# A change to a kernel

A Trainium2 kernel in raw Bass. Each change is traced through the code before it is run; then its result is given, and at the end why.

## The inputs

From the reference program:

~~~python
D_MODEL = 1024
BATCH = 1
SEQ = 256
DEPTH = 2
PLE_DIM = 256
FOX_HEADS = 8
FOX_HEAD_DIM = 64
FOX_WIDTH = FOX_HEADS * FOX_HEAD_DIM
Q_BLOCK = 128
POOL_WINDOWS = (2, 4, 8, 16)
POOL_GROUPS = 4
POOL_GROUP_DIM = 128
POOL_WIDTH = POOL_GROUPS * POOL_GROUP_DIM
GDN_HEADS = 4
GDN_HEAD_DIM = 128
GDN_WIDTH = GDN_HEADS * GDN_HEAD_DIM
GDN_CONV = 4
GDN_CHUNK = 64
N_BRANCHES = 3
IN_SPLITS = (3 * FOX_WIDTH, FOX_HEADS, POOL_WIDTH, 3 * GDN_WIDTH, GDN_HEADS, GDN_HEADS, GDN_WIDTH, N_BRANCHES * D_MODEL)
IN_WIDTH = sum(IN_SPLITS)
PEER_HEADS = 8
PEER_KEYS = 128
PEER_N_EXPERTS = PEER_KEYS * PEER_KEYS
PEER_QUERY_DIM = 256
PEER_HALF = PEER_QUERY_DIM // 2
PEER_TOPK = 16
PEER_TOKEN_BLOCK = 128
DEEPNORM_ALPHA = (2 * DEPTH) ** 0.25
DEEPNORM_BETA = (8 * DEPTH) ** -0.25
LN_EPS = 1e-5
RMS_EPS = 1e-6
L2_EPS = 1e-6
kernel_name = "hybrid_fox_pool_gdn_peer_deepnorm"
_drawn_inputs = setup_inputs
def setup_inputs(seed: int = 0) -> dict:
    key = jax.random.key(seed)
    ks = jax.random.split(key, 26)
    f32 = jnp.float32
    nrm = lambda k, shape, s: jax.random.normal(k, shape, f32) * s
    dt = jnp.exp(jax.random.uniform(ks[9], (DEPTH, GDN_HEADS), f32, math.log(1e-3), math.log(1e-1)))
    return {
        "x": nrm(ks[0], (BATCH, SEQ, D_MODEL), 1.0),
        "p": nrm(ks[1], (DEPTH, BATCH, SEQ, PLE_DIM), 1.0),
        "w_in": nrm(ks[2], (DEPTH, D_MODEL, IN_WIDTH), D_MODEL ** -0.5),
        "fox_fb": 3.0 + nrm(ks[3], (DEPTH, FOX_HEADS), 0.5),
        "pool_w": nrm(ks[4], (DEPTH, POOL_GROUPS, POOL_GROUP_DIM, POOL_GROUP_DIM), POOL_GROUP_DIM ** -0.5),
        "pool_scale": 1.0 + nrm(ks[5], (DEPTH, POOL_WIDTH), 0.1),
        "gdn_conv": nrm(ks[6], (DEPTH, GDN_CONV, 1, 3 * GDN_WIDTH), GDN_CONV ** -0.5),
        "gdn_a_log": jnp.log(jax.random.uniform(ks[7], (DEPTH, GDN_HEADS), f32, 1.0, 16.0)),
        "gdn_dt_bias": dt + jnp.log(-jnp.expm1(-dt)),
        "gdn_norm": 1.0 + nrm(ks[8], (DEPTH, GDN_HEAD_DIM), 0.05),
        "w_branch": nrm(ks[10], (DEPTH, N_BRANCHES, FOX_WIDTH, D_MODEL), FOX_WIDTH ** -0.5),
        "w_out": nrm(ks[11], (DEPTH, D_MODEL, D_MODEL), D_MODEL ** -0.5 * DEEPNORM_BETA),
        "ln1_g": 1.0 + nrm(ks[12], (DEPTH, D_MODEL), 0.05),
        "ln1_b": nrm(ks[13], (DEPTH, D_MODEL), 0.02),
        "peer_wq": nrm(ks[14], (DEPTH, D_MODEL, PEER_HEADS * PEER_QUERY_DIM), D_MODEL ** -0.5),
        "peer_k1": nrm(ks[15], (DEPTH, PEER_HEADS, PEER_KEYS, PEER_HALF), PEER_HALF ** -0.5),
        "peer_k2": nrm(ks[16], (DEPTH, PEER_HEADS, PEER_KEYS, PEER_HALF), PEER_HALF ** -0.5),
        "peer_u": nrm(ks[17], (DEPTH, PEER_N_EXPERTS, D_MODEL), D_MODEL ** -0.5),
        "peer_v": nrm(ks[18], (DEPTH, PEER_N_EXPERTS, D_MODEL), DEEPNORM_BETA),
        "ple_gate": nrm(ks[19], (DEPTH, D_MODEL, D_MODEL), D_MODEL ** -0.5),
        "ple_proj": nrm(ks[20], (DEPTH, PLE_DIM, D_MODEL), PLE_DIM ** -0.5 * DEEPNORM_BETA),
        "ln2_g": 1.0 + nrm(ks[21], (DEPTH, D_MODEL), 0.05),
        "ln2_b": nrm(ks[22], (DEPTH, D_MODEL), 0.02),
    }
def setup_inputs(seed=0):
    import zlib
    import numpy as np
    out = dict(_drawn_inputs(seed))
    spreads = {}
    factors = {}
    for name, (base, spread) in spreads.items():
        noise = np.random.default_rng([zlib.crc32(name.encode()), seed]).standard_normal(out[name].shape)
        drawn = base * np.exp(spread * noise) if base else spread * noise
        out[name] = __import__('jax').numpy.asarray(drawn.astype(out[name].dtype))
    for name, factor in factors.items():
        out[name] = (out[name] * factor).astype(out[name].dtype)
    return out
~~~

## The kernel

This version passes the check below. Parts that the changes do not touch are left out, as marked.

~~~python
import itertools
from contextlib import ExitStack
import numpy as np
import concourse.bass as bass
from concourse import mybir
F32 = mybir.dt.float32
F32R = mybir.dt.float32r
U32 = mybir.dt.uint32
ALU = mybir.AluOpType
ACT = mybir.ActivationFunctionType
AX_X = mybir.AxisListType.X
P = 128
D = 1024
KT = D // P
T = 256
NB = T // P
DEPTH = 2
PLE = 256
FH, FD = 8, 64
GH, GD = 4, 128
# ... lines 21 to 24 left out
EH, KEYS, TOPK = 8, 128, 16
NE = KEYS * KEYS
# ... lines 27 to 30 left out
CAND_RUNS = ((0, 1, 16), (1, 1, 8), (2, 1, 5), (3, 1, 4), (4, 1, 3), (5, 3, 2), (8, 8, 1))
NCAND = sum(n * w for _, n, w in CAND_RUNS)
# ... lines 33 to 38 left out
C_BAND = C_LEV + LEVELS * CHUNK
C_IOTA = C_BAND + 3 * 4 * P
C_SIGN = C_IOTA + 64
NCONST = C_SIGN + 16
# ... lines 43 to 45 left out
Q_PW = Q_WS + KT * 16
Q_PT = Q_PW + 512
NPARAM = Q_PT + 2 * T
# ... lines 49 to 55 stand in the diff
    s += [("smallT",), ("pool", 0), ("pool", 1), ("small", 0), ("small", 1), ("softplus",)]
    s += [("gdn", 0, 0), ("gdn", 0, 1), ("cum", 0), ("cum", 1), ("cumT",)]
# ... lines 58 to 74 left out
    def br(n):
        return [[("br", n, c, b) for b in range(2)] for c in range(2)]
    chain = []
    for lev in range(1, LEVELS):
        chain.append([("y", lev, c) for c in range(2)])
        chain.append([(k, lev, c) for k in (("ty", "uy") if lev < LEVELS - 1 else ("uy",)) for c in range(2)])
# ... lines 81 to 88 left out
    for i in range(max(len(chain), len(fill))):
        s += chain[i] if i < len(chain) else []
        s += fill[i] if i < len(fill) else []
# ... lines 92 to 115 stand in the diff
def group_list():
    g = []
    for kind in ("pool", "gdn0", "gdn1", "gdn2", "z", "fq", "fk", "fv"):
        if kind in ("fq", "fk"):
            g.append(([(kind, 0), (kind, 1)], True, [None, (kind, 0), None, (kind, 1)]))
        elif kind[:3] == "gdn":
            st = [("gdn", int(kind[3]), p) for p in range(2)]
# ... lines 123 to 125 left out
    for kind, n in (("gate", 0), ("gate", 1), ("br", 0), ("br", 1), ("gate", 2), ("br", 2)):
        if kind == "gate":
            g += [([(kind, n, c, 0), (kind, n, c, 1)], True, [None, None, None, (kind, n, c, 1)]) for c in range(2)]
# ... lines 129 to 142 stand in the diff
PIECES = [(i, j) for i, g in enumerate(GROUPS) for j in range(len(g[2]))]
# ... lines 144 to 150 stand in the diff
        late = st[len(st) // 2] if lo else st[0]
        for j, step in enumerate((st[0], st[0], late, late)):
            at.setdefault(step, []).append((b, j))
    return at
def put_splits(at, step, places):
    for j, at_step in enumerate(places):
# ... lines 157 to 182 stand in the diff
        def sb(name, cols, dt=F32):
            return ctx.enter_context(nc.sbuf_tensor(name, [P, cols], dt))
        def sem(name):
            return ctx.enter_context(nc.semaphore(name))
        cst = sb("cst", NCONST)
# ... lines 188 to 199 left out
        hT = hidden_r.rearrange("p (i k t) -> p i k t", i=2, k=KT)
# ... lines 201 to 219 left out
        lt, att, Um = (at(7168 + 1024 * i, 512).rearrange("p (b n) -> p b n", b=2) for i in range(3))
# ... lines 221 to 232 left out
        DT = at(20492, 512).rearrange("p (b n) -> p b n", b=2)
        osq = at(20492, 512)
# ... lines 235 to 240 stand in the diff
        scs = scs_flat.rearrange("p (b l n) -> p b l n", b=2, l=16)
        sl = at(14336, 256).rearrange("p (s n) -> p s n", s=2)
        tv = at(14592, 32).rearrange("p (s k) -> p s k", s=2)
        tif = at(14624, 32).rearrange("p (s k) -> p s k", s=2)
        cand, candi = at(14656, NCAND), at(14720, NCAND)
        top, posf, idxf, texp = (at(14784 + 16 * i, 16) for i in range(4))
        eq = at(14848, TOPK * NCAND).rearrange("p (k c) -> p k c", k=TOPK)
# ... lines 248 to 250 left out
        posu = sb("posu", TOPK, U32)
        idxu = sb("idxu", NB * RANKS, U32)
# ... lines 253 to 271 left out
        psum = ctx.enter_context(nc.psum_tensor("psum", [P, NBANK, 512], F32))
# ... lines 273 to 278 left out
        after = cst[:, C_AFTER:C_AFTER + P]
# ... lines 280 to 289 left out
        def over(ap, n):
            return ap.unsqueeze(2).broadcast_to([ap.shape[0], ap.shape[1], n])
        def each(ap, n):
            return ap.unsqueeze(1).broadcast_to([ap.shape[0], n, ap.shape[1]])
        ident_in, consts_in, consts_back, out_sent = sem("ident_in"), sem("consts_in"), sem("consts_back"), sem("out_sent")
        x_in = [sem(f"x_in{b}") for b in range(NB)]
        params_in, ln_in = sem("params_in"), sem("ln_in")
        piece_in = [sem(f"piece_in{i}") for i in range(RAWS)]
        piece_used, w_hi_ready = sem("piece_used"), sem("w_hi_ready")
        w_lo_ready, pool_lo_ready = sem("w_lo_ready"), sem("pool_lo_ready")
        act_hi_ready, small_hi_ready, small_lo_ready = (sem(n) for n in ("act_hi_ready", "small_hi_ready", "small_lo_ready"))
        bank_filled = [sem(f"bank_filled{i}") for i in range(NBANK)]
        bank_drained = [sem(f"bank_drained{i}") for i in range(NBANK)]
        dve_step, act_step = sem("dve_step"), sem("act_step")
        sp_neg, sp_exp, sp_one, sp_ln, logs_ready = (sem(n) for n in ("sp_neg", "sp_exp", "sp_one", "sp_ln", "logs_ready"))
        ecum_ready, dt_ready, conv_ready, silu_ready = (sem(n) for n in ("ecum_ready", "dt_ready", "conv_ready", "silu_ready"))
        sq_ready, ss_ready, rs_ready = (sem(n) for n in ("sq_ready", "ss_ready", "rs_ready"))
        u_init, x1_ready, x_ready = (sem(n) for n in ("u_init", "x1_ready", "x_ready"))
        fmax_ready, fexp_ready = sem("fmax_ready"), sem("fexp_ready")
# ... lines 309 to 315 stand in the diff
        dot_ready, dot_used, diag_ready, row_used = (sem(n) for n in ("dot_ready", "dot_used", "diag_ready", "row_used"))
        acc_filled, acc_drained, base_ready = sem("acc_filled"), sem("acc_drained"), sem("base_ready")
# ... lines 318 to 322 left out
        def filled(L, step):
            b, use = place(L, step)
            return bank_filled[b], use + 1
        def drained(L, step):
            b, use = place(L, step)
            return bank_drained[b], use + 1
# ... lines 329 to 344 left out
        def lo_ready(L, piece):
            if piece in POOL_LO:
                return pool_lo_ready, L * len(POOL_LO) + POOL_LO.index(piece) + 1
            return w_lo_ready, L * len(DVE_LO) + DVE_LO.index(piece) + 1
        def split_at(L, step):
# ... lines 350 to 361 stand in the diff
                return [brT[:, 0, i, 2 * step[1]:2 * step[1] + 2, :] for i in range(2)]
            b = step[1]
            return [brT[:, 1 if kind == "foT" else 0, i, :, b * P:(b + 1) * P] for i in range(2)]
        block = ctx.enter_context(nc.Block())
        @block.sync
        def _(sp):
            sp.dma_start(cst[:, C_ID:C_ID + P], consts[:, C_ID:C_ID + P]).then_inc(ident_in, 16)
# ... lines 369 to 383 left out
        def _(pool):
# ... lines 385 to 387 left out
            for L in range(DEPTH):
                for step in STEPS:
# ... lines 390 to 398 left out
                    if step == ("at", 1):
                        pool.wait_ge(cum_out, 16 * (L + 1))
                        pool.wait_ge(*filled(L, ("t4", 3, 1)))
# ... lines 402 to 404 left out
                        pool.dma_start(ckeys, every.broadcast_to([P, FH, T])).then_inc(ckeys_in, 16)
                        pool.wait_ge(cdiag_in, 16 * (L + 1))
                        nc.gpsimd.tensor_tensor(cdiag, cdiag, each(cmask, FH), ALU.add).then_inc(cmask_added, 1)
                        pool.wait_ge(ckeys_in, 16 * (L + 1))
                        nc.gpsimd.tensor_tensor(ckeys[:, :, P:T], ckeys[:, :, P:T], each(cmask, FH), ALU.add).then_inc(cmask_added, 1)
                    if kind == "y" and step[2] and step[1] < LEVELS - 1:
                        pool.wait_ge(*dense_consts(L))
                        for c in range(2):
# ... lines 413 to 420 stand in the diff
                    if step == ("select", 0):
                        pool.wait_ge(h1_ready, NB * (L + 1))
                        pool.dma_start(lnr[:, :], lnrows[L, 1]).then_inc(ln_in, 16)
# ... lines 424 to 432 stand in the diff
                        if n == RANKS - 1 and L + 1 < DEPTH:
                            pool.wait_ge(*filled(L, ("pp", 1, 1)))
                            pool.dma_start(par[:, :], params[L + 1]).then_inc(params_in, 16)
                    if kind == "experts":
                        b = step[1]
                        n0 = (L * NB + b) * RANKS
                        with pool.Fori(0, EH) as r:
# ... lines 440 to 447 stand in the diff
                                    pool.wait_ge(idx_staged, r * 2 + (L * 2 * EH + i // RING + 1))
                                    pool.nop(nofuse=True)
                                nc.gpsimd.indirect_dma_start(
                                    slots[i % RING][:, :], None, experts[:, :],
                                    bass.IndirectOffsetOnAxis(stage[:, i:i + 1], 0)).then_inc(slot_in[i % RING], 16)
                    if kind == "ln2" and step[1] == 1 and L + 1 < DEPTH:
                        pool.wait_ge(acc_filled, NB * (L + 1))
                        pool.dma_start(cst[:, C_DMASK:C_DMASK + 2 * D], consts[:, C_DMASK:C_DMASK + 2 * D]).then_inc(consts_back, 16)
                        pool.wait_ge(h2_ready, NB * (L + 1))
                        pool.dma_start(lnr[:, :], lnrows[L + 1, 0]).then_inc(ln_in, 16)
        @block.tensor
        def _(pe):
            mm, tp = nc.tensor.matmul, nc.tensor.transpose
            pe.wait_ge(ident_in, 16)
            def split(L, g, j):
                n = split_number(L, (g, j))
                pe.wait_ge(*lo_ready(L, (g, j)))
                return w_hi[:, n % HIS, :], w_lo[:, raw_slot(L, (g, j)), :]
            def whole(L, g, j):
                pe.wait_ge(*loaded(L, (g, j)))
                return raw[:, raw_slot(L, (g, j)), :]
            def read(L, g, j, last):
                if GROUPS[g][2][j] is None:
                    last.then_inc(piece_used, 1)
            def mm3(dst, left, right, start, stop):
                mm(dst, left[0], right[0], start=start, stop=False)
                mm(dst, left[0], right[1], start=False, stop=False)
                return mm(dst, left[1], right[0], start=False, stop=stop)
            def token_major(L, g, pieces, src, blocks, kt, uses):
                for j in pieces:
                    w = split(L, g, j)
                    for ps, b in blocks:
                        for i in range(2):
                            k = 2 * (j - pieces[0]) + i
                            last = mm3(ps, [src[:, i2, k, b * P:(b + 1) * P] for i2 in range(2)], [x[:, i * 512:(i + 1) * 512] for x in w], k == 0, k == kt - 1)
                        if j == pieces[-1]:
                            ends[b] = last
# ... lines 485 to 497 stand in the diff
                for k in range(KT):
                    last = mm3(ps[:, i * T:(i + 1) * T], [x[:, k * P:(k + 1) * P] for x in w], [hT[:, i2, k, :] for i2 in range(2)], k == 0, k == KT - 1)
                read(L, g, j, last)
                return last
# ... lines 502 to 512 left out
            for L in range(DEPTH):
                for step in STEPS:
# ... lines 515 to 531 left out
                    if kind == "experts":
# ... lines 533 to 538 left out
                        def weigh(r, i, ends):
                            pe.wait_ge(diag_ready, r * TOPK + (n0 + i + 2))
# ... lines 541 to 549 left out
                        pe.wait_ge(acc_filled, L * NB + b + 1)
                        pe.sem_inc(row_used, 1)
                        continue
# ... lines 553 to 559 stand in the diff
                        blocks = []
                        for b in range(2):
                            bk, use = place(L, ("pg", c, b))
                            if j == 0:
                                pe.wait_ge(bank_drained[bk], use)
                            blocks.append((psum[:, bk, :], b))
                        gate_piece(L, c, j, blocks)
                        if j == 3:
                            for b in range(2):
                                ends[b].then_inc(bank_filled[place(L, ("pg", c, b))[0]], 1)
# ... lines 570 to 572 left out
                    bk, use = place(L, step)
# ... lines 574 to 600 left out
                    elif kind == "smallT":
                        pe.wait_ge(small_lo_ready, L + 1)
                        for b in range(2):
                            for q in range(2):
                                pe.wait_ge(*drained(L, ("hT", b, q)))
# ... lines 606 to 611 left out
                    elif kind in ("pool", "z", "fv", "gate"):
                        token_major(L, g, range(4), hT, blocks, KT, True)
                    elif kind == "wq0":
                        for q in range(2):
# ... lines 616 to 622 stand in the diff
                        b = step[1]
                        pe.wait_ge(logs_ready, L + 1)
# ... lines 625 to 801 left out
        def _(act):
            AC = nc.scalar.activation
            links = [0]
            def link(ins, r=None):
                links[0] += 1
                ins.then_inc(act_step, 1)
                act.wait_ge(act_step, links[0] if r is None else r * ROW_LINKS + links[0])
                if r is not None:
                    act.nop(nofuse=True)
# ... lines 811 to 822 left out
            act.sem_inc(dot_used, TOPK)
            for L in range(DEPTH):
                for step in STEPS:
# ... lines 826 to 828 left out
                    if step == ("hT", 0, 0):
                        act.wait_ge(params_in, 16 * (L + 1))
                        AC(w_small[:, 0, :], par[:, Q_WS:Q_WS + KT * 16], ACT.Copy).then_inc(small_hi_ready, 1)
                    if L == 0 and step == ("smallT",):
                        for piece in first_group(0):
                            split_hi(*piece)
                    if step == ("ln2", 0):
                        for piece in first_group(L + 1):
# ... lines 837 to 842 stand in the diff
                        act.wait_ge(sp_neg, L + 1)
                        AC(spe, spz, ACT.Exp).then_inc(sp_exp, 1)
# ... lines 845 to 861 left out
                    if kind == "texp":
                        act.wait_ge(top_ready, L * 2 * EH + step[1] + 1)
                        AC(texp, texp, ACT.Exp).then_inc(texp_ready, 1)
                        continue
                    if kind == "row":
                        _, r, i = step
                        n = r * TOPK + i
                        n0, g0 = L * NB * RANKS, L * NB * EH
                        if i == 0:
                            act.wait_ge(wts_ready, g0 + r + 1)
                        act.wait_ge(dot_ready, n0 + n + 1)
                        AC(gel[:, i:i + 1], dots[:, i:i + 1], ACT.Gelu).then_inc(dot_used, 1)
                        act.wait_ge(dot_used, n0 + n + 1 + TOPK)
# ... lines 875 to 882 stand in the diff
                        n0 = (L * NB + step[1]) * RANKS
                        g0 = (L * NB + step[1]) * EH
                        b = step[1]
                        def head(r, beside, looped=True):
                            act.wait_ge(wts_ready, r + (g0 + 1))
                            act.nop(nofuse=True)
                            AC(wst[:, :], wts[:, bass.ds(r * TOPK + b * RANKS, TOPK)], ACT.Copy).then_inc(wts_staged, 1)
                            act.wait_ge(wts_staged, r + (L * EH + 1))
                            act.nop(nofuse=True)
                            for i in range(TOPK):
                                act.wait_ge(dot_ready, r * TOPK + (n0 + i + 1))
# ... lines 894 to 901 left out
                                if i == 12 and beside == "select":
                                    act.wait_ge(top_ready, r + (g0 + AHEAD + 1))
                                    act.nop(nofuse=True)
                                    AC(texp, texp, ACT.Exp).then_inc(texp_ready, 1)
# ... lines 906 to 913 left out
                        head(EH - 2, "norm", False)
                        head(EH - 1, None, False)
                        continue
# ... lines 917 to 923 stand in the diff
                        act.wait_ge(*drained(L, step))
                        AC(ecum[:, b, :], cpos[:, b, :], ACT.Exp).then_inc(ecum_ready, 1)
                        continue
# ... lines 927 to 1005 left out
                    elif kind == "pt":
                        _, b, hp = step
                        w = 2 * (b + 1) * P
                        last = AC(fP[:, hp % 2, 0:w], ps[:, 0:w], ACT.Copy)
                    elif kind == "gate":
                        _, n, c, b = step
# ... lines 1012 to 1017 stand in the diff
                    elif kind == "wq":
                        k = 2 * step[2]
                        last = AC(qpT[:, k:k + 2, :], ps.rearrange("p (k t) -> p k t", k=2), ACT.Copy)
# ... lines 1021 to 1029 left out
                    last.then_inc(done, 1)
# ... lines 1031 to 1035 left out
        def _(dve):
            TT, TS, STT, CP = nc.vector.tensor_tensor, nc.vector.tensor_scalar, nc.vector.scalar_tensor_tensor, nc.vector.tensor_copy
            links = [0]
            def link(ins, r=None):
                links[0] += 1
                ins.then_inc(dve_step, 1)
# ... lines 1042 to 1047 stand in the diff
                    last = nc.vector.max(tv[:, s, 0:8], sl[:, s, :])
                link(last, r)
# ... lines 1050 to 1069 left out
                for a, n, w in CAND_RUNS:
                    for dst, src in ((cand, tv), (candi, tif)):
                        o_ = dst[:, col:col + n * w].rearrange("p (n w) -> p n w", n=n)
                        last = TT(o_, over(src[:, 0, a:a + n], w), each(src[:, 1, 0:w], n), ALU.add)
                    col += n * w
# ... lines 1075 to 1097 stand in the diff
                link(nc.vector.tensor_reduce(tsum[:, :], texp, AX_X, ALU.add), r)
                link(nc.vector.reciprocal(trec[:, :], tsum[:, :]), r)
                TS(wts[:, bass.ds(g * TOPK, TOPK)], texp, trec[:, 0:1], None, ALU.mult).then_inc(wts_ready, 1)
            def statistics(src):
# ... lines 1102 to 1105 left out
                TS(mv[:, 1:2], mv[:, 1:2], LN_EPS, None, ALU.add).then_inc(var_ready, 1)
                yield
            def norm(src, r, b, n, ready):
# ... lines 1109 to 1111 left out
                STT(h[:, b, :], r, rstd[:, 0:1], lnr[:, D:2 * D], ALU.mult, ALU.add).then_inc(ready, 1)
# ... lines 1113 to 1116 left out
            def split_lo(L, piece):
                n, s = split_number(L, piece), raw_slot(L, piece)
                dve.wait_ge(w_hi_ready, n + 1)
                TT(w_lo[:, s, :], raw[:, s, :], w_hi[:, n % HIS, :].bitcast(F32), ALU.subtract).then_inc(w_lo_ready, 1)
            dve.sem_inc(diag_ready, 1)
            for L in range(DEPTH):
# ... lines 1123 to 1129 stand in the diff
                    if kind == "softplus":
                        dve.wait_ge(*drained(L, ("small", 1)))
                        dve.wait_ge(consts_in, 16)
                        link(TT(spy, sm[:, :, 0:12], each(cst[:, C_SIGN:C_SIGN + 12], 2), ALU.mult))
                        STT(spz, spy, -1.0, spy, ALU.mult, ALU.min).then_inc(sp_neg, 1)
# ... lines 1135 to 1137 left out
                        TS(spu, spe, 1.0, None, ALU.add).then_inc(sp_one, 1)
# ... lines 1139 to 1188 left out
                    if kind == "select":
                        dve.wait_ge(*drained(L, ("sc", 0, step[1])))
# ... lines 1191 to 1194 left out
                        continue
                    if kind == "row":
# ... lines 1197 to 1214 stand in the diff
                        continue
                    if kind == "experts":
                        b = step[1]
                        n0 = (L * NB + b) * RANKS
                        def head(r, beside, looped):
                            choose = iter(())
                            if beside == "select":
                                choose = select_head(L, r + (b * EH + AHEAD), r if looped else None)
                            elif beside == "norm":
                                choose = itertools.chain(statistics(base[:, 0, :]), norm(base[:, 0, :], base[:, 0, :], 0, L * 4 + 3, h2_ready))
                            for i in range(TOPK):
                                dve.wait_ge(dot_used, r * TOPK + (n0 + i + 1))
                                dve.wait_ge(slot_in[i % RING], r * 32 + (n0 // RING + i // RING + 1) * 16)
# ... lines 1228 to 1244 left out
                    bk, use = place(L, step)
                    done = bank_drained[bk]
# ... lines 1247 to 1260 left out
                    if step in HI_STEPS:
# ... lines 1262 to 1267 left out
                        elif kind == "oT":
                            last = STT(lo, ps.rearrange("p (k t) -> p k t", k=4), par[:, Q_NORM:Q_NORM + 1], hi.bitcast(F32), ALU.mult, ALU.subtract)
# ... lines 1270 to 1275 stand in the diff
                    elif kind == "cum":
                        b = step[1]
                        dve.wait_ge(*filled(L, step))
                        TS(cneg[:, b, :], ps[:, 0:12], -1.0, None, ALU.mult)
                        CP(cpos[:, b, :], ps[:, 8:16]).then_inc(done, 1)
                    elif kind == "gbc":
                        b = step[1]
                        dve.wait_ge(*drained(L, ("cum", b)))
                        dve.wait_ge(*filled(L, step))
# ... lines 1285 to 1420 left out
        for kind, (rb, tb) in enumerate(((0, 0), (0, 1), (1, 1))):
# ... lines 1422 to 1431 left out
def kernel(x, p, w_in, fox_fb, pool_w, pool_scale, gdn_conv, gdn_a_log, gdn_dt_bias, gdn_norm, w_branch, w_out,
# ... lines 1433 to 1451 left out
    for L in range(DEPTH):
        def put(step, w, by_tile=False):
# ... lines 1454 to 1458 left out
        for step, start in zip((("pool", 0), ("gdn", 0, 0), ("gdn", 1, 0), ("gdn", 2, 0), ("z", 0), ("fq", 0), ("fk", 0), ("fv", 0)), columns):
# ... lines 1460 to 1468 left out
        for hd in range(EH):
# ... lines 1470 to 1472 left out
        for hd in range(EH):
# ... lines 1474 to 1481 left out
        small = np.concatenate([w_in[L][:, o_f:o_f + FH], w_in[L][:, o_a:o_a + GH], w_in[L][:, o_b:o_b + GH]], 1)
# ... lines 1483 to 1487 left out
    experts = np.concatenate([peer_u.reshape(DEPTH * NE, D), peer_v.reshape(DEPTH * NE, D)], 1)
# ... lines 1489 to 1497 left out
~~~

## The check

Each version is built for the chip and then run in the instruction-level simulator with its race detector on. The run must end, and the outputs must be finite and agree with the reference within bounds. A version can fail by a data race, a semaphore race, a deadlock, NaN or inf, wrong values, a read of memory that it has not written, or a refusal by the build. The simulator fills memory that was never written with NaN and refuses most reads of bytes that still belong to an earlier tile.

## Change 1, to the kernel above

~~~diff
--- before.py
+++ after.py
@@ -49,7 +49,9 @@
 RING = 8
 RANKS = EH * TOPK
 AHEAD = 2
-SELECT_LINKS = 20
+SELECT_LINKS = 24
+RAW_HEADS = 3
+HALF = TOPK // 2
 ROW_LINKS = TOPK
 def steps():
     s = [("hT", b, q) for b in range(2) for q in range(2)]
@@ -92,24 +94,25 @@
     s += tail
     s += sum(br(2), [])
     s += [("mT", b, q) for b in range(2) for q in range(2)]
-    s += [("out", 0, 0), ("out", 0, 1), ("out", 1, 0), ("stats", 0), ("ln1", 0), ("out", 1, 1), ("stats", 1)]
-    s += [("pp", 0, 0), ("h1T", 0, 0), ("h1T", 0, 1), ("ln1", 1), ("pp", 1, 0), ("wq0", 0), ("h1T", 1, 0), ("h1T", 1, 1)]
-    s += [("sc", 0, 0), ("pp", 0, 1), ("wq0", 1), ("sc", 1, 0), ("pp", 1, 1), ("select", 0)]
-    s += [("wqh", 0, 1), ("wq", 0, 1), ("sc", 0, 1), ("sc", 1, 1), ("texp", 0), ("select", 1)]
-    s += [("wqh", 1, 0), ("wq", 1, 0), ("sc", 0, 2), ("sc", 1, 2), ("texp", 1)]
-    s += [("pgw", 0, j) for j in range(4)]
-    beside = {(hd - 3, 3): [("wqh", hd // 2, hd % 2)] for hd in range(3, EH)}
-    beside |= {(hd - 3, 6): [("wq", hd // 2, hd % 2)] for hd in range(3, EH)}
-    beside |= {(hd - 3, 9): [("sc", 0, hd), ("sc", 1, hd)] for hd in range(3, EH)}
-    beside[0, 5] = [("pg", 0, 0), ("pg", 0, 1)]
-    beside |= {(5, 3 + 3 * j): [("pgw", 1, j)] for j in range(4)}
-    beside[5, 12] += [("pg", 1, 0), ("pg", 1, 1)]
+    s += [("out", 0, 0), ("out", 0, 1), ("out", 1, 0), ("stats", 0), ("ln1", 0), ("out", 1, 1)]
+    s += [("h1T", 0, 0), ("h1T", 0, 1), ("h1hi", 0), ("stats", 1), ("ln1", 1), ("wq0", 0), ("sc", 0, 0)]
+    s += [("h1T", 1, 0), ("h1T", 1, 1), ("select", 0), ("h1hi", 1), ("wq0", 1), ("sc", 1, 0), ("texp", 0)]
+    s += [("wqh", 0, 1), ("wq", 0, 1), ("sc", 0, 1), ("sc", 1, 1)]
+    s += [("wqh", 1, 0), ("wq", 1, 0), ("sc", 0, 2), ("sc", 1, 2)]
+    beside = {(0, 9): [("wqh", 1, 1)], (0, 12): [("wq", 1, 1)], (0, 14): [("sc", 0, 3), ("sc", 1, 3)]}
+    beside |= {(hd - 3, 3): [("wqh", hd // 2, hd % 2)] for hd in range(4, EH)}
+    beside |= {(hd - 3, 6): [("wq", hd // 2, hd % 2)] for hd in range(4, EH)}
+    beside |= {(hd - 3, 9): [("sc", 0, hd), ("sc", 1, hd)] for hd in range(4, EH)}
+    beside |= {(5, 1): [("pp", 0, 0), ("pp", 1, 0)], (5, 4): [("pp", 0, 1), ("pp", 1, 1)]}
+    beside |= {at: [("pgw", 0, j)] for j, at in enumerate(((5, 7), (5, 10), (5, 13), (6, 0)))}
+    beside |= {at: [("pgw", 1, j)] for j, at in enumerate(((6, 4), (6, 7), (6, 10), (6, 13)))}
+    beside |= {(6 + c, 2 - c): [("pg", c, 0), ("pg", c, 1)] for c in range(2)}
     for r in range(EH):
         for i in range(TOPK):
             s += [("row", r, i)] + beside.get((r, i), [])
     s += [("ln2", 0), ("experts", 1), ("ln2", 1)]
     return s
-NO_BANK = {"softplus", "onorm", "stats", "ln1", "ln2", "select", "texp", "wqh", "pgw", "row", "experts"}
+NO_BANK = {"softplus", "onorm", "stats", "ln1", "ln2", "select", "texp", "h1hi", "wqh", "pgw", "row", "experts"}
 STEPS = steps()
 FILLS = [s for s in STEPS if s[0] not in NO_BANK]
 NBANK = 6
@@ -129,14 +132,16 @@
         else:
             g.append(([(kind, n, c, b) for c in range(2) for b in range(2)], True, [None, (kind, n, 0, 1), None, (kind, n, 1, 1)]))
     g += [([("out", c, 0), ("out", c, 1)], True, [None, None, None, ("out", c, 1)]) for c in range(2)]
+    for hd in range(EH):
+        if hd:
+            made = ("wq", hd // 2, hd % 2)
+            g.append(([made], hd >= RAW_HEADS, [None, made]))
+        else:
+            g.append(([("wq0", 0), ("wq0", 1)], False, [("wq0", 1), ("wq0", 1)]))
+        g.append(([("sc", 0, hd), ("sc", 1, hd)], False, [("sc", 1, hd)]))
     g.append(([("pp", c, b) for b in range(2) for c in range(2)], False, [("pp", 0, 1), ("pp", 1, 1)]))
-    for hd in range(EH):
-        made = [("wq", hd // 2, hd % 2)] if hd else [("wq0", 0), ("wq0", 1)]
-        g.append((made, True, [None, made[-1]]))
-        g.append(([("sc", 0, hd), ("sc", 1, hd)], False, [("sc", 1, hd)]))
-        if hd in (2, EH - 1):
-            c = int(hd > 2)
-            g.append(([("pg", c, 0), ("pg", c, 1)], True, [None, None, None, ("pg", c, 1)]))
+    for c in range(2):
+        g.append(([("pg", c, 0), ("pg", c, 1)], True, [None, None, None, ("pg", c, 1)]))
     return g
 GROUPS = group_list()
 GROUP_OF = {step: i for i, g in enumerate(GROUPS) for step in g[0]}
@@ -144,7 +149,7 @@
 SPLIT_PIECES = [(i, j) for i, j in PIECES if GROUPS[i][1]]
 COUNTED = [(i, j) for i, j in PIECES if GROUPS[i][2][j] is None]
 def dense_splits(lo):
-    order = [i for i, g in enumerate(GROUPS) if g[1] and g[0][0][0] not in ("wq0", "wq", "pg")]
+    order = [i for i, g in enumerate(GROUPS) if g[1] and g[0][0][0] not in ("wq", "pg")]
     at = {}
     for a, b in zip(order, order[1:]):
         st = GROUPS[a][0]
@@ -157,26 +162,23 @@
         at.setdefault(at_step, []).append((GROUP_OF[step], j))
 def splits():
     at = dense_splits(False)
-    put_splits(at, ("wq0", 0), (("out", 0, 1), ("out", 1, 1)))
-    put_splits(at, ("wq", 0, 1), (("pp", 1, 0), ("pp", 0, 1)))
-    put_splits(at, ("wq", 1, 0), (("wqh", 0, 1), ("wq", 0, 1)))
-    put_splits(at, ("pg", 0, 0), (("sc", 0, 1), ("select", 1), ("wqh", 1, 0), ("wqh", 1, 0)))
-    for hd in range(3, EH):
+    put_splits(at, ("wq", 1, 1), [("row", 0, i) for i in (4, 6)])
+    for hd in range(4, EH):
         put_splits(at, ("wq", hd // 2, hd % 2), [("row", hd - 3, i) for i in (0, 2)])
-    put_splits(at, ("pg", 1, 0), [("row", 5, i) for i in (1, 4, 7, 10)])
+    put_splits(at, ("pg", 0, 0), [("row", 5, i) for i in (4, 7, 10, 13)])
+    put_splits(at, ("pg", 1, 0), [("row", 6, i) for i in (1, 4, 7, 10)])
     return at
 def lo_splits():
     at = dense_splits(True)
-    put_splits(at, ("wq0", 0), (("out", 1, 0), ("pp", 0, 0)))
-    put_splits(at, ("wq", 1, 0), (("wqh", 0, 1), ("wqh", 0, 1)))
-    put_splits(at, ("pg", 0, 0), (("texp", 0),) * 4)
-    for hd in range(3, EH):
+    put_splits(at, ("wq", 1, 1), [("row", 0, i) for i in (8, 10)])
+    for hd in range(4, EH):
         put_splits(at, ("wq", hd // 2, hd % 2), [("row", hd - 3, i) for i in (1, 3)])
-    put_splits(at, ("pg", 1, 0), [("row", 5, i) for i in (2, 5, 8, 11)])
+    put_splits(at, ("pg", 0, 0), [("row", 5, i) for i in (5, 8, 11, 14)])
+    put_splits(at, ("pg", 1, 0), [("row", 6, i) for i in (2, 5, 8, 11)])
     return at
 SPLIT_AT = splits()
 LO_SPLIT_AT = lo_splits()
-POOL_LO = [(GROUP_OF["wq", 0, 1], j) for j in range(2)]
+POOL_LO = [(GROUP_OF["wq", 1, 1], j) for j in range(2)]
 DVE_LO = [piece for piece in SPLIT_PIECES if piece not in POOL_LO]
 def build(nc, x, weights, params, lnrows, consts, experts, cum_rows, out):
     with ExitStack() as ctx:
@@ -235,6 +237,7 @@
         rr = at(1024, 2048).rearrange("p (b d) -> p b d", b=2)
         slots = [at(2 * D * i, 2 * D) for i in range(4)] + [at(21516 + 2 * D * i, 2 * D) for i in range(2)]
         slots += [at(15648, 2 * D), cst[:, C_DMASK:C_DMASK + 2 * D]]
+        h1w = slots[7].rearrange("p (k t) -> p k t", k=KT)
         qpT = at(20320, 1024).rearrange("p (k t) -> p k t", k=4)
         base = at(8192, 2048).rearrange("p (b d) -> p b d", b=2)
         scs_flat = at(10240, 4096)
@@ -309,7 +312,7 @@
         cum_out, ckeys_in, cdiag_in, cmask_added = (sem(n) for n in ("cum_out", "ckeys_in", "cdiag_in", "cmask_added"))
         oss_ready, ors_ready, on_ready = (sem(n) for n in ("oss_ready", "ors_ready", "on_ready"))
         merged_ready, var_ready, rstd_ready = (sem(n) for n in ("merged_ready", "var_ready", "rstd_ready"))
-        h1_ready, h2_ready = sem("h1_ready"), sem("h2_ready")
+        h1_ready, h2_ready, h1_hi_ready, h1_lo_ready = (sem(n) for n in ("h1_ready", "h2_ready", "h1_hi_ready", "h1_lo_ready"))
         top_ready, texp_ready, idx_ready, wts_ready = (sem(n) for n in ("top_ready", "texp_ready", "idx_ready", "wts_ready"))
         slot_in = [sem(f"slot_in{i}") for i in range(RING)]
         idx_staged, wts_staged = sem("idx_staged"), sem("wts_staged")
@@ -350,12 +353,12 @@
             return [(L, piece) for piece in SPLIT_AT.get(step, ())]
         def first_group(L):
             return [(L, (0, j)) for j in range(len(GROUPS[0][2]))] if L < DEPTH else []
-        HI_STEPS = [st for st in FILLS if st[0] in ("hT", "h1T", "mT", "poolmix", "foT", "oT")]
+        HI_STEPS = [st for st in FILLS if st[0] in ("hT", "mT", "poolmix", "foT", "oT")]
         def hi_count(L, step):
             return L * len(HI_STEPS) + HI_STEPS.index(step) + 1
         def split_target(step):
             kind = step[0]
-            if kind in ("hT", "h1T", "mT"):
+            if kind in ("hT", "mT"):
                 _, b, q = step
                 return [hT[:, i, 4 * q:4 * q + 4, b * P:(b + 1) * P] for i in range(2)]
             if kind == "poolmix":
@@ -413,8 +416,15 @@
                             pool.wait_ge(*filled(L, ("y", step[1], c)))
                         for b in range(2):
                             nc.gpsimd.tensor_tensor(heads(Xm[:, b, :]), heads(lt[:, b, :]), each(lev(step[1] + 1), GH), ALU.mult).then_inc(x_ready, 1)
-                    if step == ("pp", 0, 1):
-                        for piece in POOL_LO:
+                    if kind == "h1hi":
+                        b = step[1]
+                        tok = slice(b * P, (b + 1) * P)
+                        for q in range(2):
+                            ks = slice(4 * q, 4 * q + 4)
+                            pool.wait_ge(h1_hi_ready, 2 * (L * NB + b) + q + 1)
+                            nc.gpsimd.tensor_tensor(hT[:, 1, ks, tok], h1w[:, ks, tok], hT[:, 0, ks, tok].bitcast(F32), ALU.subtract).then_inc(h1_lo_ready, 1)
+                    for piece in LO_SPLIT_AT.get(step, ()):
+                        if piece in POOL_LO:
                             n, rs = split_number(L, piece), raw_slot(L, piece)
                             pool.wait_ge(w_hi_ready, n + 1)
                             nc.gpsimd.tensor_tensor(w_lo[:, rs, :], raw[:, rs, :], w_hi[:, n % HIS, :].bitcast(F32), ALU.subtract).then_inc(pool_lo_ready, 1)
@@ -424,9 +434,12 @@
                     if kind == "row":
                         _, r, i = step
                         n = r * TOPK + i
-                        if i == 0:
-                            pool.wait_ge(idx_ready, L * NB * EH + r + 1)
+                        if i % HALF == 0:
+                            pool.wait_ge(idx_ready, 2 * (L * NB * EH + r) + i // HALF + 1)
                         pool.wait_ge(row_used, L * NB * RANKS + n + 1)
+                        if n == RING - 1:
+                            pool.wait_ge(*filled(L, ("wq", 1, 0)))
+                            pool.wait_ge(h1_lo_ready, 4 * (L + 1))
                         nc.gpsimd.indirect_dma_start(
                             slots[n % RING][:, :], None, experts[:, :],
                             bass.IndirectOffsetOnAxis(idxu[:, n:n + 1], 0)).then_inc(slot_in[n % RING], 16)
@@ -440,8 +453,8 @@
                             for i in range(TOPK):
                                 pool.wait_ge(row_used, r * TOPK + (n0 + i + 1))
                                 pool.nop(nofuse=True)
-                                if i == 0:
-                                    pool.wait_ge(idx_ready, r + ((L * NB + b) * EH + 1))
+                                if i % HALF == 0:
+                                    pool.wait_ge(idx_ready, r * 2 + (2 * (L * NB + b) * EH + i // HALF + 1))
                                     pool.nop(nofuse=True)
                                 if i % RING == 0:
                                     nc.gpsimd.tensor_copy(stage[:, i:i + RING], idxu[:, bass.ds(r * TOPK + (b * RANKS + i), RING)]).then_inc(idx_staged, 1)
@@ -485,13 +498,19 @@
                     if uses and j != pieces[-1]:
                         read(L, g, j, last)
             def first_query(L, ps, b):
-                g = GROUP_OF["wq0", b]
                 for i in range(2):
-                    w = split(L, g, i)
+                    w = whole(L, GROUP_OF["wq0", b], i)
                     for k in range(KT):
-                        last = mm3(ps[:, i * P:(i + 1) * P], [x[:, k * P:(k + 1) * P] for x in w], [hT[:, i2, k, b * P:(b + 1) * P] for i2 in range(2)], k == 0, k == KT - 1)
-                    if b:
-                        read(L, g, i, last)
+                        last = mm(ps[:, i * P:(i + 1) * P], w[:, k * P:(k + 1) * P], h1w[:, k, b * P:(b + 1) * P], start=k == 0, stop=k == KT - 1)
+                return last
+            def query_half(L, g, ps, i):
+                if GROUPS[g][1]:
+                    pe.wait_ge(h1_lo_ready, 4 * (L + 1))
+                    return feature_half(L, g, ps, i, i)
+                w = whole(L, g, i)
+                for k in range(KT):
+                    last = mm(ps[:, i * T:(i + 1) * T], w[:, k * P:(k + 1) * P], h1w[:, k, :], start=k == 0, stop=k == KT - 1)
+                read(L, g, i, last)
                 return last
             def feature_half(L, g, ps, j, i):
                 w = split(L, g, j)
@@ -553,7 +572,7 @@
                     if kind == "wqh":
                         bk, use = place(L, ("wq",) + step[1:])
                         pe.wait_ge(bank_drained[bk], use)
-                        feature_half(L, GROUP_OF[("wq",) + step[1:]], psum[:, bk, :], 0, 0)
+                        query_half(L, GROUP_OF[("wq",) + step[1:]], psum[:, bk, :], 0)
                         continue
                     if kind == "pgw":
                         _, c, j = step
@@ -616,7 +635,7 @@
                             pe.wait_ge(*drained(L, ("h1T", step[1], q)))
                         last = first_query(L, ps, step[1])
                     elif kind == "wq":
-                        last = feature_half(L, g, ps, 1, 1)
+                        last = query_half(L, g, ps, 1)
                     elif kind in ("gdn", "fq", "fk"):
                         last = feature_major(L, g, ps, step[-1])
                     elif kind == "cum":
@@ -837,6 +856,14 @@
                             split_hi(*piece)
                     if kind in ("select", "stats", "wqh", "pgw"):
                         continue
+                    if kind == "h1hi":
+                        b = step[1]
+                        tok = slice(b * P, (b + 1) * P)
+                        for q in range(2):
+                            ks = slice(4 * q, 4 * q + 4)
+                            act.wait_ge(*drained(L, ("h1T", b, q)))
+                            AC(hT[:, 0, ks, tok], h1w[:, ks, tok], ACT.Copy).then_inc(h1_hi_ready, 1)
+                        continue
                     if step in (("softplus",), ("tr", 0, 0), ("mT", 0, 0), ("ln2", 1)) or kind == "onorm":
                         roots()
                     if kind == "softplus":
@@ -875,8 +902,8 @@
                         link(AC(gw[:, i:i + 1], gel[:, i:i + 1], ACT.Copy, scale=wts[:, n:n + 1]))
                         act.wait_ge(row_used, n0 + n + RING - 3)
                         AC(diag[:, i % 4, :], ident, ACT.Copy, scale=gw[:, i:i + 1]).then_inc(diag_ready, 1)
-                        if i == 12:
-                            act.wait_ge(top_ready, g0 + r + AHEAD + 1)
+                        if i in ((6, 13) if r == 0 else (12,)):
+                            act.wait_ge(top_ready, g0 + (r + AHEAD if i > 6 else 1) + 1)
                             AC(texp, texp, ACT.Exp).then_inc(texp_ready, 1)
                         continue
                     if kind == "experts":
@@ -917,7 +944,7 @@
                     ps = bank(L, step)
                     bk, use = place(L, step)
                     done = bank_drained[bk]
-                    if kind in ("small", "lt", "at", "ty", "uy", "dS", "br", "out"):
+                    if kind in ("small", "lt", "at", "ty", "uy", "dS", "br", "out") or step == ("h1T", 0, 1):
                         continue
                     if kind == "cum":
                         b = step[1]
@@ -1012,6 +1039,9 @@
                         if n == 2:
                             act.wait_ge(*drained(L, ("br", 0, c, b)))
                         last = AC(gates[:, n % 2, b, c * 512:(c + 1) * 512], ps, ACT.Sigmoid)
+                    elif kind == "h1T":
+                        _, b, q = step
+                        last = AC(h1w[:, 4 * q:4 * q + 4, b * P:(b + 1) * P], ps.rearrange("p (k t) -> p k t", k=4), ACT.Copy)
                     elif kind == "wq0":
                         b = step[1]
                         last = AC(qpT[:, 0:2, b * P:(b + 1) * P], ps[:, 0:2 * P].rearrange("p (k t) -> p k t", k=2), ACT.Copy)
@@ -1042,6 +1072,15 @@
                 dve.wait_ge(dve_step, links[0] if r is None else r * SELECT_LINKS + links[0])
                 if r is not None:
                     dve.nop(nofuse=True)
+            def numbers(L, g, half, r):
+                ks = slice(half * HALF, (half + 1) * HALF)
+                link(CP(posf[:, ks], posu[:, ks]), r)
+                link(TT(eq[:, ks, :], each(cst[:, C_IOTA:C_IOTA + NCAND], HALF), over(posf[:, ks], NCAND), ALU.is_equal), r)
+                yield
+                link(TT(eq[:, ks, :], eq[:, ks, :], each(candi, HALF), ALU.mult), r)
+                yield
+                link(nc.vector.tensor_reduce(idxf[:, ks], eq[:, ks, :], AX_X, ALU.add), r)
+                TS(idxu[:, bass.ds(g * TOPK + half * HALF, HALF)], idxf[:, ks], float(L * NE), None, ALU.add).then_inc(idx_ready, 1)
             def select_head(L, g, r=None):
                 link(CP(sl, scs_flat[:, bass.ds(g * 2 * KEYS, 2 * KEYS)].rearrange("p (s n) -> p s n", s=2)), r)
                 for s in range(2):
@@ -1075,23 +1114,16 @@
                 link(last, r)
                 yield
                 link(nc.vector.max(top[:, 0:8], cand), r)
-                yield
                 link(nc.vector.max_index(posu[:, 0:8], top[:, 0:8], cand), r)
                 yield
+                yield from numbers(L, g, 0, r)
+                yield
                 link(nc.vector.match_replace(cand, top[:, 0:8], cand, -3e38), r)
-                yield
                 link(nc.vector.max(top[:, 8:16], cand), r)
                 TS(texp, top, top[:, 0:1], None, ALU.subtract).then_inc(top_ready, 1)
                 link(nc.vector.max_index(posu[:, 8:16], top[:, 8:16], cand), r)
                 yield
-                link(CP(posf, posu[:, :]), r)
-                link(TT(eq, each(cst[:, C_IOTA:C_IOTA + NCAND], TOPK), over(posf, NCAND), ALU.is_equal), r)
-                yield
-                link(TT(eq, eq, each(candi, TOPK), ALU.mult), r)
-                yield
-                link(nc.vector.tensor_reduce(idxf, eq, AX_X, ALU.add), r)
-                yield
-                TS(idxu[:, bass.ds(g * TOPK, TOPK)], idxf, float(L * NE), None, ALU.add).then_inc(idx_ready, 1)
+                yield from numbers(L, g, 1, r)
                 n = L * 2 * EH + g + 1
                 dve.wait_ge(texp_ready, n)
                 dve.nop(nofuse=True)
@@ -1123,7 +1155,8 @@
                 for step in STEPS:
                     kind = step[0]
                     for piece in LO_SPLIT_AT.get(step, ()):
-                        split_lo(L, piece)
+                        if piece in DVE_LO:
+                            split_lo(L, piece)
                     if L == 0 and step == ("smallT",):
                         for piece in first_group(0):
                             split_lo(*piece)
@@ -1197,18 +1230,21 @@
                         _, r, i = step
                         n = r * TOPK + i
                         if i == 0:
-                            choose = select_head(L, r + AHEAD)
+                            choose = itertools.chain(select_head(L, 1), select_head(L, AHEAD)) if r == 0 else select_head(L, r + AHEAD)
                         dve.wait_ge(dot_used, L * NB * RANKS + n + 1)
                         dve.wait_ge(*landed(L, n))
                         slot = slots[n % RING]
                         nc.vector.tensor_tensor_reduce(slot[:, 0:D], slot[:, 0:D], h[:, 0, :], 1.0, 0.0, ALU.mult, ALU.add, dots[:, i:i + 1]).then_inc(dot_ready, 1)
-                        if i == 0:
+                        if r == 0 and i in (1, 8):
+                            dve.wait_ge(*drained(L, ("sc", 0, 1 if i == 1 else AHEAD)))
+                        if r and i == 0:
                             if r + AHEAD < EH:
                                 dve.wait_ge(*drained(L, ("sc", 0, r + AHEAD)))
                             elif r + AHEAD == EH:
                                 for hd in range(EH):
                                     dve.wait_ge(*drained(L, ("sc", 1, hd)))
-                        next(choose, None)
+                        for _ in range(1 if r else 0 if i == 0 else 2):
+                            next(choose, None)
                         if i == TOPK - 1:
                             for _ in choose:
                                 pass
@@ -1270,6 +1306,9 @@
                         else:
                             last = TT(lo, ps.rearrange("p (k t) -> p k t", k=4), hi.bitcast(F32), ALU.subtract)
                         last.then_inc(done, 1)
+                    elif step == ("h1T", 0, 1):
+                        dve.wait_ge(*filled(L, step))
+                        CP(h1w[:, 4:8, 0:P], ps.rearrange("p (k t) -> p k t", k=4)).then_inc(done, 1)
                     elif kind == "small":
                         dve.wait_ge(*filled(L, step))
                         TT(sm[:, step[1], :], ps[:, 0:16], par[:, Q_BIAS:Q_BIAS + 16], ALU.add).then_inc(done, 1)
~~~

### Trace

1. Hunks in order.
 - `SELECT_LINKS` goes 20 to 24; `RAW_HEADS`, `HALF` = 8 are added.
 - Steps: `h1hi` added, `pp` moves to row 5, `texp` 1 and `select` 1 move into row 0, `pgw`/`pg` move to rows 5 to 7.
 - Groups: wq0 and heads 1, 2 become unsplit; `pp` and both `pg` go last.
 - Splits and `POOL_LO` (now head 3) are re-placed.
 - `h1w` aliases `slots[7]`; semaphores `h1_hi_ready`, `h1_lo_ready` are new.
 - `h1T` leaves `HI_STEPS`.
 - Pool: low half of h1, halved `idx_ready`, guard at n = 7.
 - PE: plain matmuls through `whole`, plus `query_half`.
 - ACT: `h1hi`, texp at i 6 and 13, h1T drain.
 - DVE: `numbers`, chained selects, one h1T drain.

2. Who fills `h1w`? The view is 2·D = 2048 columns = 8·256, which fits. ACT drains h1T (0,0), (1,0), (1,1); DVE drains (0,1) with `CP(h1w[:, 4:8, 0:P]`, and ACT skips exactly that step. `first_query` waits `drained(L, ("h1T", step[1], q))` for both q. Heads 1 and 2 read both blocks, and their `wqh` follows `wq0` 1 on PE, where block 1 was awaited. Each byte is written before it is read.

3. Can the h1w write hit constants still in use? The region is `C_DMASK` to +2D. h1T comes after ln1, which needs out, the merge and every masked operation before it. In layer 1 the restore `consts_back` precedes the mask readers through `dense_consts`, and h1T again follows them. `ident` and `C_IOTA` were already used beside slot 7. Closed by the data chain.

4. Can the gather into slot 7 overtake a reader? Pool at `n == RING - 1` waits for `filled(L, ("wq", 1, 0))`, the last plain head (head 2), and `h1_lo_ready >= 4 * (L + 1)`. Increments per layer are 2 blocks × 2 = 4. The low halves follow `h1_hi_ready`, so ACT's reads are finished too. All three reader engines are covered, Pool's own reads by the completion semaphore.

5. hT. ACT writes `hT[:, 0]` for block b after h1T b is drained, hence after ln1 b and both out(·, b) matmuls; out(·,1) reads block 1 only. Pool waits 2(L·2+b)+q+1: L=0 gives 1, 2, 3, 4; L=1 gives 5 to 8. For b=0, q=1, ACT has waited for DVE's drain, so Pool sees that copy. Split heads wait 4(L+1) before `feature_half`, and `pg` comes later on PE.

6. Does ln1/h1T cycle? DVE: out(1,1), h1T(0,1), stats 1, ln1 1. ACT: h1T(0,0), h1hi 0 (needs DVE's h1T drain), ln1 1. PE: h1T 0 needs only ln1 0. No loop. In `select` 0 DVE waits for texp 0; before it ACT does h1T 1, h1hi 1, wq0 1, sc(1,0), none of which needs a later DVE step.

7. Links. `numbers` has four: copy, compare, multiply, reduce. It runs twice where it ran once: 20 + 4 = 24. Visible yields before: cand, max, index, replace, index, compare, multiply, reduce = 8. After: cand, index, two, one, index, two = 8. The total is unchanged. The prefix count k is in left-out lines.

8. Row 0 deadlock? The old texp wait stood at chunk k+8 and ACT released it at i = 12, so k must be at least 4. Now chunk c runs at i = 1 + c//2. Head 1's `top_ready` is chunk k+5, for k=6 at i=6; ACT waits for it at i=6 with dots 0 to 6 posted, and DVE needs nothing from ACT there. Its texp wait, chunk k+8, is at i=7 for k=4 or 8 for k=6, after dot 7. Head 2: top at about i=13, texp wait about i=15, ACT at i=13. At i=8 DVE needs slot 8, which needs row 0 used, and ACT has done that row before its i=6 stop. No cycle.

9. Head 2's first chunk runs in the call that ends head 1. Is sc(0,2) ordered if that is i=7, before the i==8 wait? In that same call DVE has waited for texp_ready of head 1, issued by ACT at row (0,6), after ACT's own drain of sc(0,2) if ACT drains it (its drain line is left out). ACT is strict FIFO per the Trainium skill's TensorE page. With k=6 the explicit wait already precedes it. No gap shown either way.

10. `idx_ready`. Two increments per head. Pool row waits 2(16L+r)+i//8+1: r=0 gives 1 and 2, r=7 gives 15 and 16. The experts loop, L=0, b=1, r=0: 16+1 = 17 and 18, following 8 heads × 2. The halves write disjoint columns of `idxu`. ACT's counts: i=6 gives g0+2, i=13 gives g0+3, then r+3 for r from 1; row 7 reaches 10. Contiguous.

11. Splits. `SPLIT_PIECES` order is heads 3 to 7, then pg 0, pg 1. ACT issues rows 0, 1 to 4, 5, 6 in that order, and DVE rows 1 to 4, 5, 6. Head 3: hi at rows 4, 6, Pool low at 8, 10, PE at 9 and 12. Row 9 needs gather 9, issued after the Pool low of 8, so PE moves. pg 0: hi 4, low 5, PE 7; last hi 13, low 14, PE (6,0). pg 1: hi 1, PE 4, last 13.

12. Piece release. wq0 pieces are freed by `("wq0", 1)` fill; plain `query_half` counts piece 0 through `read`, piece 1 by the step. pp 0 and 1 are freed at (5,4); even a ring of four slots would have pg 0 piece 2 loaded by hi step (5,10). The ring size is left out. `par` is reloaded at n=127 after pp(1,1) filled, unchanged.

13. Banks. No bank fill stands between wqh (0,9) and wq (0,12), nor between the pgw run and its pg, so open groups keep their banks. In `first_query` two groups share a bank but run one after the other, so the `start` clear harms nothing.

14. Operands. Both plain matmul operands come from `raw` and `cst` storage as sc did with raw; Pool touches SBUF only. Handling of `h1hi` in PE and DVE falls in left-out lines; ACT has its own branch.

15. Forecast. The riskiest new access is the slot 7 gather over h1w, closed by the two waits at n = 7. Next is the doubled select pace in row 0, closed by ACT's texp at i = 6. No fault is found; the remainder rests on left-out skip lines and the yield count.

Verdict before the run: it passes the check (chance of passing: 80 in 100).

### Result

The version passed the check.

## Why change 1 passed

A near version failed with a data race:

~~~text
RaceCondition: Single-core race (core 0)
WRITE(cst) without proper synchronization with prior op READ(cst) which is Pool instruction #22, but this WRITE is only synchronized with Pool instructions through #21. The current op is SDMA packets on SWDGE queue 0 (qPoolDynamic) engines 0,1,2,3,4,5,6,7,8,9,10,11,12,13,14,15 (#13 on engine 0).
Prior Instruction I-534 :  PL TensorTensor wait:S[h1_hi_ready]>=1 out=[dt.float32r@hidden_r_set+2048:[[4096, 128], [256, 4], [1, 128]]] in=[dt.float32@cst_set+896:[[3024, 128], [256, 4], [1, 128]], dt.float32@hidden_r_set:[[4096, 128], [256, 4], [1, 128]]] op=AluOpType.subtract  update:S[h1_lo_ready]++1
[cut]
~~~

From that version to this one:

~~~diff
--- before.py
+++ after.py
@@ -440,4 +440,5 @@
                         if n == RING - 1:
                             pool.wait_ge(*filled(L, ("wq", 1, 0)))
+                            pool.wait_ge(h1_lo_ready, 4 * (L + 1))
                         nc.gpsimd.indirect_dma_start(
                             slots[n % RING][:, :], None, experts[:, :],
~~~

The easiest place to break is `h1w`. It is a view of `slots[7]`, which is `cst[:, C_DMASK:C_DMASK + 2 * D]`, and the row gather with n = 7 overwrites that storage. Its last readers sit on three engines: PE in the plain query matmuls, ACT in the `h1hi` copies, and Pool in its `h1hi` subtract.

`pool.wait_ge(*filled(L, ("wq", 1, 0)))` covers PE, because head 2 is the last one that reads `h1w`. It says nothing of Pool's subtracts, since the plain matmuls never wait on `h1_lo_ready`. `pool.wait_ge(h1_lo_ready, 4 * (L + 1))` covers them: two blocks times two halves give four increments per layer. Each subtract follows its `h1_hi_ready`, so ACT's reads are covered as well.

The near version lacks only that second wait. Its message names the SWDGE write to `cst` against I-534, the Pool TensorTensor with `wait:S[h1_hi_ready]>=1` and `update:S[h1_lo_ready]++1`. That is the subtract for layer 0, block 0, q = 0. The write was ordered only through Pool #21, while the read is #22.

The message shows the deciding point: issuing a DMA from Pool after a Pool compute instruction does not order the two. The Trainium skill's GPSIMD page agrees that completion gates only what waits on the instruction's semaphore.

The trace in hindsight. The forecast was right. Step 4 decided it: it names both waits at n = 7, counts 2 × 2 = 4 increments and gives the completion semaphore as what orders Pool's own reads. The near version's run confirms that this wait is needed. Step 3 closed on "the data chain" with `dense_consts` left out. Steps 7 and 8 rest on an unprinted prefix count k, step 9 on an unprinted drain of `("sc", 0, 2)`, step 12 on an unprinted ring size, and step 14 leaves the skip of `h1hi` on PE and DVE to unprinted lines. The pass settles these doubts for the simulator only; a run on the chip is not run.

To carry over. When a new buffer aliases a slot that an indirect DMA refills, list its last readers on every engine, the issuing one included. Check that the DMA waits for a completion count covering each of them.
